# A change to a kernel

A Trainium2 kernel in raw Bass. Each change is traced through the code before it is run; then its result is given, and at the end why.

## The inputs

From the reference program:

~~~python
D_MODEL = 1024
BATCH = 1
SEQ = 256
DEPTH = 2
DEC_BATCH = 8
DEC_SEQ = 4
PAST_LEN = 2048
PAGE_SIZE = 128
POOL_WINDOWS = (2, 4, 8, 16)
N_POOL_GROUPS = len(POOL_WINDOWS)
POOL_GROUP = D_MODEL // 8
POOL_W = N_POOL_GROUPS * POOL_GROUP
POOL_STATE = max(POOL_WINDOWS) - 1
ATT_GROUPS = ((128, 1), (512, 4), (2048, 16))
N_ATT_GROUPS = len(ATT_GROUPS)
HEAD_DIM = 64
HEADS_PER_GROUP = D_MODEL // 128
N_ATT_HEADS = N_ATT_GROUPS * HEADS_PER_GROUP
GROUP_W = HEADS_PER_GROUP * HEAD_DIM
QKV_W = N_ATT_GROUPS * GROUP_W
ATT_OUT_W = GROUP_W
N_BRANCH = 2
IN_COLS = POOL_W + 3 * QKV_W + N_BRANCH * D_MODEL
Q_BLOCK = 128
ALIBI_MAX = 8.0
D_FF = ((8 * D_MODEL // 3 + 255) // 256) * 256
N_EXPERTS = 8
TOP_K = 2
D_FF_EXPERT = 7 * D_MODEL // 2
MOE_BLOCK_ROWS = 512
N_DENSE = (DEPTH + 1) // 2
N_MOE = DEPTH // 2
RMS_EPS = 1e-6
NEG_INF = -1e30
kernel_name = 'hybrid_pool_dilated_attn_decoder_step'
~~~

The reference program's inputs, by name, type and shape:

~~~text
x_prompt: float32 [1, 256, 1024]
x_sample: float32 [8, 4, 1024]
state_pool: float32 [2, 8, 15, 512]
cache_kv_g0: float32 [2, 8, 128, 2, 8, 64]
cache_kv_g1: float32 [2, 8, 512, 2, 8, 64]
cache_kv_g2: float32 [2, 8, 2048, 2, 8, 64]
norm_attn: float32 [2, 1024]
w_in: float32 [2, 1024, 7168]
q_norm: float32 [2, 64]
k_norm: float32 [2, 64]
w_pool: float32 [2, 4, 128, 128]
pool_scale: float32 [2, 512]
w_branch_pool: float32 [2, 512, 1024]
w_branch_attn: float32 [2, 512, 1024]
w_out: float32 [2, 1024, 1024]
norm_ffn: float32 [2, 1024]
w1_dense: float32 [1, 1024, 2816]
w3_dense: float32 [1, 1024, 2816]
w2_dense: float32 [1, 2816, 1024]
router_w: float32 [1, 1024, 8]
router_b: float32 [1, 8]
we_gate: float32 [1, 8, 1024, 3584]
we_up: float32 [1, 8, 1024, 3584]
we_down: float32 [1, 8, 3584, 1024]
~~~

## The kernel

This version passes the check below. Parts that the changes do not touch are left out, as marked.

~~~python
import numpy as np
from contextlib import ExitStack
import concourse.bass as bass
from concourse import mybir
from concourse.alu_op_type import AluOpType as ALU
F32 = mybir.dt.float32
I32 = mybir.dt.int32
U32 = mybir.dt.uint32
F32R = mybir.dt.float32r
ACT = mybir.ActivationFunctionType
AX = mybir.AxisListType
PART = 128
D = 1024
KT = D // PART
SEQ, DB, DS = 256, 8, 4
NS = DB * DS
T = SEQ + NS
LAYERS = 2
H, HD, G = 8, 64, 3
GW = H * HD
J = GW // PART
QKV = G * GW
HEADS = G * H
QUAD = 32
POOL_W = 512
PG = POOL_W // PART
IN_COLS = POOL_W + 3 * QKV + 2 * D
# ... lines 28 to 34 left out
NE, FE = 8, 3584
# ... lines 36 to 39 left out
CH = 2048
RING = 5
SRING = 2
UNIT, UNITS_HELD = 512, 24
HB = 2
BH = DB // HB
ROWS = BH * DS * H
TT = ((0, 128), (128, 128), (256, 32))
SLOTS = 96
SB = SLOTS // QUAD
BLOCKS = 3
EW = (384, 512)
EA = (0, EW[0])
EXTRA = NE * (BLOCKS - 1)
ITEMS = NE + EXTRA
LOW, HIGH = 41216, 11984
SLOPES = np.exp2(-8.0 * np.arange(1, G * H + 1) / (G * H)).astype(np.float32).reshape(G, H)
def shape_constants():
# ... lines 58 to 61 left out
    keys = np.arange(SEQ)[None, :]
    for at, g, d in ((0, 0, 2 * p - keys), (SEQ, 0, 2 * p + 1 - keys), (2 * SEQ, 1, 2 * (p - f)), (2 * SEQ + PART, 2, 2 * (p - f))):
# ... lines 64 to 78 left out
        for half in range(HB):
# ... lines 80 to 101 left out
def value_loads():
    out = [(kind, n) for kind, n, x in V_STEPS if x == 0]
    for gate in range(1, KT):
        i = out.index(("G", gate))
        if out[i - 1][0] == "V":
# ... lines 107 to 115 stand in the diff
    def at(self, L, n):
        return self.before + L * self.layer + n
class Banks:
    def __init__(self):
        self.where, self.uses, self.turn = {}, [0] * 8, {}
    def put(self, name, pool=tuple(range(8))):
        n = self.turn.get(pool, 0)
        self.turn[pool] = n + 1
# ... lines 124 to 130 stand in the diff
NU = len(UNITS)
BLOCK_AT, BLOCK_W = (0, 256, 384), (256, 128, 128)
ACT_SCALED = 2
K_STORES = [(g, tt) for g in range(G) for tt in range(3) if (g, tt) != (0, 0)]
def cache_tiles():
    out = [(0, b, 0, b, None) for b in range(BH)]
    for g in (1, 2):
        for t in range(DS):
            out += [(1 + DS * (g - 1) + t, b, g, b, t) for b in range(BH)]
    return out
TILES = cache_tiles()
# ... lines 142 to 158 stand in the diff
for _i in range(3):
    AFTER[16 + 2 * _i] = [("bc", 4 * _i + _x) for _x in range(4)]
    AFTER.setdefault(KEY_FACTORS_AT[_i], []).extend([("bc", 12 + 4 * _i + _x) for _x in range(4)])
ROW_TILES = {31: [("kt", 0), ("vt", 0)], 32: [("vt", 1)], 34: [("kt", 1)], 35: [("kt", 2), ("vt", 2)]}
for _n, _kinds in ROW_TILES.items():
# ... lines 164 to 167 left out
def section_pre():
    js = [(("x", tt, 0), None) for tt in range(3)] + [(("gain", 0), None)]
    return js + [(("x", tt, 1), None) for tt in range(3)]
def column_job(n):
    return ("z", n) if n < 24 else ("zv", n - 24)
def branch_tiles(i):
# ... lines 174 to 179 stand in the diff
        if n == 2:
            js.append((("ssq", 0), (3,)))
        if n in (2, 14):
            js.append((("hs", n // 12), SUMS))
        js.append((column_job(n), SIX))
        js += [(job, SIX) for job in AFTER.get(n, [])]
        if n == SCORES_AT:
            js += [(("S", 0, he), SUMS) for he in range(2)]
# ... lines 188 to 206 stand in the diff
            if (gate, x) == (KT - 1, 1):
                js.append((("ex", 1), KPOOL))
        if gate == 0:
            js += [(("pt", 1), KPOOL), (("pn", 1), KPOOL)]
        elif gate == EX0_GATE:
            js.append((("ex", 0), KPOOL))
# ... lines 213 to 216 left out
def section_dense():
    js = [(("ssq", 1), None)]
# ... lines 219 to 221 left out
def section_moe_prep():
    js = [(("rl", 0), (0,))] + [(("xt", tt, hf), (1, 2, 3, 4, 5, 7)) for hf in range(2) for tt in range(3)]
# ... lines 224 to 226 left out
GATE_BANKS, UP_BANKS, PAIR, FOUR, ALL = (0, 1, 2), (3, 4, 5), (6, 7), (6, 7, 4, 5), tuple(range(8))
# ... lines 228 to 233 left out
def section_moe_item(before, ahead, extra=False):
    js = [(("eg", 0, r), GATE_BANKS) for r in range(SB)]
# ... lines 236 to 244 left out
        b.turn, start = {}, list(b.uses)
        b.where = {}
        for job, pool in section:
# ... lines 248 to 251 left out
N_IN = (IN_COLS - 2 * D) // 256
N_CACHE = 2 * HB * (1 + 2 * BH)
N_MERGE = 3 * KT // 2 + KT // 2
N_ATT = N_IN + N_CACHE + N_MERGE
N_UP, N_DOWN = 2 * (FF // 256), FT // 2
N_DENSE = N_UP + N_DOWN
# ... lines 258 to 261 left out
    at, out, held = 0, [], []
# ... lines 263 to 269 left out
        at = (at + n) % UNITS_HELD
    assert at == 0
    return out
E_CHUNKS = expert_chunks()
E_SEMS = N_EXPERT // 2
C_CACHE, C_MERGE, C_UP, C_DOWN = N_IN, N_IN + N_CACHE, N_ATT, N_ATT + N_UP
# ... lines 276 to 280 left out
KINDS = chunk_kinds()
C_OF = [c for c, kind in enumerate(KINDS) if kind == "W"]
W_OF = {c: w for w, c in enumerate(C_OF)}
NW_LAYER, NW_ATT = len(C_OF), sum(kind == "W" for kind in KINDS[:N_ATT])
NW = NW_LAYER + NW_ATT
# ... lines 286 to 292 stand in the diff
def build(nc, io):
    plans = plan([("pre", section_pre()), ("att", section_attention()), ("dense", section_dense())])
# ... lines 295 to 297 left out
    mplans = plan([("prep", section_moe_prep() + section_four(0, UP_BANKS)), ("first", section_moe_item(False, True)),
# ... lines 299 to 301 left out
    with ctx:
        sem = lambda name: ctx.enter_context(nc.semaphore(name))
# ... lines 304 to 307 left out
        def take(n, at=None):
# ... lines 309 to 312 left out
        def view(at, *shape):
            n = int(np.prod(shape))
            assert at + n <= LOW or LOW <= at and at + n <= LOW + HIGH, (at, n)
            flat = low_part[:, at:at + n] if at < LOW else high_part[:, at - LOW:at - LOW + n]
            if len(shape) == 1:
                return flat
            names = "abcd"[:len(shape)]
            kw = {names[i]: shape[i] for i in range(1, len(shape))}
            return flat.rearrange(f"p ({' '.join(names)}) -> p {' '.join(names)}", **kw)
# ... lines 322 to 327 left out
        def strided(base, skip, *dims):
            return bass.AP(base.tensor, base.offset + skip, [list(base.ap[0])] + [list(d) for d in dims])
        ring_at = take(RING * CH)
        ws_at = take(SRING * 2 * CH)
# ... lines 332 to 376 left out
        qT, kT = view(q_at, 12, T), view(k_at, 12, T)
# ... lines 378 to 393 left out
        q_all = view(strips_at, 12, BH, DS, H)
        q_one_at = strips_at + 12 * ROWS
        q_one = view(q_one_at, 2 * J, BH * DS, 32)
        assert 12 * ROWS + 2 * J * BH * DS * 32 <= place["at"] - strips_at
        s_probs = [view(p_at + 480 * i, G, 160) for i in range(HB)]
        sp_at = [p_at + 960, v_at]
        sp_all = [view(a, BH, DS * H) for a in sp_at]
        sp_one = [view(a + ROWS, 2, BH * DS, 32) for a in sp_at]
        sp_new = [view(a + ROWS + 1024, G, ROWS) for a in sp_at]
# ... lines 403 to 408 stand in the diff
        assert pool_at == att_at + J * T
        branch_split = [split_view("pool_branch_split", strips_at + KT * T, 2, 4, T), split_view("att_branch_split", v_at, 2, 4, T)]
# ... lines 411 to 468 left out
        def slot(c):
            return slots[c % RING]
        def expert_chunk(c):
            at, n, _ = E_CHUNKS[c]
# ... lines 473 to 482 left out
        router_scaled = sem("router_gains_applied")
        rows_copied = sem("router_rows_copied")
# ... lines 485 to 490 stand in the diff
        ident_loaded = sem("identity_loaded")
        x_loaded = [sem(f"x_columns_loaded{hf}") for hf in range(2)]
        half_loaded = sem("half_chunk_loaded")
        tables_loaded = sem("tables_loaded")
        first_half = sem("first_half_chunk_ready")
        first_high = sem("first_half_chunk_high")
        sq_sum = Tally(sem("squares_added"), 2 * (KT - 1))
        gate_scaled = Tally(sem("gate_scaled"), 2 * KT)
        gate_ready = Tally(sem("gate_ready"), 2 * KT)
        hs_biased = Tally(sem("head_sums_biased"), 2)
        head_root = Tally(sem("head_root_ready"), 2)
# ... lines 502 to 506 left out
        gain_ready = Tally(sem("gain_ready"), 2)
        sq_ready = Tally(sem("squares_ready"), 16)
        rstd_ready = Tally(sem("rstd_ready"), 2)
        xn_ready = Tally(sem("xn_ready"), KT)
        win_ready = Tally(sem("window_ready"), 1 + 2 + 3 + 4)
        mean_ready = Tally(sem("mean_ready"), 2 * PG)
        hsq_ready = Tally(sem("head_squares_ready"), 24)
        hrstd_ready = Tally(sem("head_rstd_ready"), 2)
# ... lines 515 to 521 stand in the diff
        ml_ready = Tally(sem("merged_low_ready"), KT)
        hh_ready = sem("hidden_high_ready")
        silu_ready = sem("up_silu_ready")
# ... lines 525 to 529 left out
        max_ready = Tally(sem("max_ready"), 16)
        exp_ready = Tally(sem("exp_ready"), 16)
        rden_ready = Tally(sem("rden_ready"), 16)
        p_ready = Tally(sem("probs_ready"), 16 - 2 * ACT_SCALED)
        p_first = Tally(sem("first_probs_ready"), 2 * ACT_SCALED)
        scored = Tally(sem("cache_chunk_scored"), (NQ - 1) * HB)
        s_max = Tally(sem("s_max_ready"), HB)
        s_exp = Tally(sem("s_exp_ready"), HB)
        s_rden = Tally(sem("s_rden_ready"), HB)
        s_p = Tally(sem("s_probs_ready"), HB)
        merged_ready = Tally(sem("merged_ready"), KT)
# ... lines 541 to 563 left out
            def ps(self, job):
                return psum[:, self.bank(job), :]
# ... lines 566 to 568 left out
            def wait_full(self, e, job):
                b, u = self.where[job]
                e.wait_ge(full[b], self.base(b) + u + 1)
            def wait_read(self, e, job):
                b, u = self.where[job]
                e.wait_ge(free[b], self.base(b) + u + 2)
# ... lines 575 to 594 left out
        def wait_chunk(e, L, c):
            e.wait_ge(loaded[c % RING], 16 * (L * dmas_until(N_LAYER, c % RING) + dmas_until(c + 1, c % RING)))
# ... lines 597 to 600 left out
        def wait_cache_slot(e, L, S, m):
            q = m // BH - CACHE_SLOTS // BH
            if q >= 0:
                half, n = q // NQ, q % NQ
                if n == NQ - 1:
                    S.wait_full(e, ("ss", half))
                else:
                    e.wait_ge(scored.sem, scored.at(L, half * (NQ - 1) + n + 1))
# ... lines 609 to 611 left out
        def through_extras(e, item, at_end=None):
            e.wait_ge(flags_ready, 1)
            items = e.value_load(flags_i[0:1, 2, EXTRA - 1:EXTRA], min_val=NE, max_val=ITEMS)
            with e.If(items > NE):
                with e.Fori(0, EXTRA) as x:
                    flag = e.value_load(flags_i[0:1, 0, bass.ds(x, 1)], min_val=0, max_val=1)
                    seq = e.value_load(flags_i[0:1, 1, bass.ds(x, 1)], min_val=NE, max_val=ITEMS - 1)
                    with e.If(flag > 0):
# ... lines 620 to 636 stand in the diff
            e.dma_start(ident, io["const_a"][:, 0:PART]).then_inc(ident_loaded, 16)
            def columns(w, a):
                return w.rearrange("(k p) n -> p k n", p=PART)[:, :, a:a + 256]
            for hf in range(2):
                for tt, (a, n) in enumerate(TT):
                    src = io["x_prompt"][0, a:a + n, :] if tt < 2 else io["x_sample"].rearrange("b t d -> (b t) d")
                    half = slice(D // 2 * hf, D // 2 * (hf + 1))
                    e.dma_start(x_raw[0:n, tt, half], src[:, half]).then_inc(x_loaded[hf], 16)
# ... lines 645 to 647 left out
            def send(L, c, parts):
                assert len(parts) == DMAS[c]
                before = L * N_LAYER + c - RING
                if before >= 0:
# ... lines 652 to 659 stand in the diff
                for c in range(N_IN):
                    if (L, c) == (0, 0):
                        continue
                    send(L, c, [(view(slot(c), KT, 256), columns(io["w_in"][L], 256 * c))])
                    if (L, c) == (0, RING - 1):
                        e.dma_start(view(const_at + PART, const_end - const_at - PART), io["const_a"][:, PART:])\
                            .then_inc(tables_loaded, 16)
                def send_cache(c):
                    kv, half, n = CACHE_ORDER[c] // (HB * NQ), CACHE_ORDER[c] // NQ % HB, CACHE_ORDER[c] % NQ
                    b0 = half * BH
                    if n == 0:
                        src = io["cache_kv_g0"][L, b0:b0 + BH, :, kv].rearrange("b m h d -> m b (h d)")
                    else:
# ... lines 673 to 684 stand in the diff
                    c += 1
                for i in range(KT // 2):
                    dst = view(slot(c), 2, 4, 256)
                    send(L, c, [(dst[:, b], columns(io[name][L], 256 * i))
                                for b, name in enumerate(("w_branch_pool", "w_branch_attn"))])
# ... lines 690 to 705 left out
            e.wait_ge(split_used, NW_LAYER + W_OUT)
            e.dma_start(view(moe_const_at, 128 * (1 + SB) + 3 + SB), io["const_m"]).then_inc(moe_small, 16)
            e.wait_ge(lo_ready, NW)
            e.wait_ge(v_stored, LAYERS * 16 * len(K_STORES))
            e.wait_ge(u_stored, LAYERS * 16 * U_STORES)
            e.wait_ge(copied, LAYERS * 16)
            for i in range(K_HOMES):
                e.wait_ge(k_stored[i], LAYERS * 16 * (len(K_STORES) // K_HOMES))
            def send_item(ex, seq):
                down = io["we_down"][0, ex].rearrange("(f p) n -> p f n", p=PART)
                for c in range(N_EXPERT):
                    at, n, last_held = E_CHUNKS[c]
                    if isinstance(seq, int) and seq == 0 and at + n > RING * CH:
                        e.wait_ge(split_used, NW)
                    e.wait_ge(expert_used, seq * N_EXPERT + N_EXPERT + last_held + 1)
                    if c < 4 * KT:
                        g, b, k = c // (2 * KT), c // KT % 2, c % KT
                        dst, src = expert_chunk(c), io[("we_gate", "we_up")[b]][0, ex, 128 * k:128 * (k + 1), 4 * EA[g]:4 * EA[g] + n]
                    else:
                        i = c - 4 * KT
                        dst, src = expert_chunk(c).rearrange("p (f n) -> p f n", f=2), down[:, 2 * i:2 * i + 2, :]
                    e.dma_start(dst, src).then_inc(expert_loaded[c % E_SEMS], 16)
            for i in range(NE):
                send_item(i, i)
            def store_y(tt):
                a, n = TT[tt]
                dst = io["y_prompt"][0, a:a + n, :] if tt < 2 else io["y_sample"].rearrange("b t d -> (b t) d")
                e.dma_start(dst, x_tok[0:n, tt, :]).then_inc(y_stored, 16)
# ... lines 734 to 746 left out
        def _(e):
            done = []
            def signal(r, inc):
                if inc is not None:
                    r.then_inc(inc, 1)
                elif done:
                    r.then_inc(done.pop(0), 1)
            def mm(out, lhsT, rhs, start, stop, inc=None, mixed=False):
                signal(e.matmul(out, lhsT, rhs, start=start, stop=stop, skip_group_check=mixed), inc)
# ... lines 756 to 758 left out
            def turn(out, in_, inc=None):
# ... lines 760 to 774 left out
            def chunk(L, w):
                e.wait_ge(lo_ready, L * NW_LAYER + w + 1)
# ... lines 777 to 801 left out
            def attention(L):
# ... lines 803 to 855 left out
                def scores(v):
                    j, qt = UNITS[v]
                    for he in range(2):
                        S.wait_free(e, ("S", v, he))
                    for g in range(G):
                        at, w = BLOCK_AT[g], BLOCK_W[g]
                        for he in range(2):
                            p = slice(64 * he, 64 * he + 64)
                            keys = kT[p, 4 * g + j, 0:SEQ]
                            mm(S.ps(("S", v, he))[:, at:at + w], tile_tokens(qT[p, 4 * g + j, 0:SEQ], qt),
                               tile_tokens(keys, qt) if g else keys, True, True,
                               full[S.bank(("S", v, he))] if g == G - 1 else None)
# ... lines 868 to 877 stand in the diff
                    for job in AFTER.get(n, []):
                        kind, i = job[0:2]
# ... lines 880 to 918 left out
                def values(v):
# ... lines 920 to 922 left out
                    for he in range(2):
                        S.wait_read(e, ("T", v, he))
# ... lines 925 to 939 left out
                def turn_cache(half, n):
                    job = ("kT", half, n)
                    tile = cache_tile(0, half, n)
                    S.wait_free(e, job)
                    for j in range(J):
                        turn(S.ps(job)[:, 128 * j:128 * (j + 1)], tile[:, 128 * j:128 * (j + 1)],
                             full[S.bank(job)] if j == J - 1 else None)
                    release(n)
# ... lines 948 to 954 stand in the diff
                               q_all[:, 4 * g + j].rearrange("p b t h -> p (b t h)"), kT[:, 4 * g + j, SEQ:T],
                               g == 0 and j == 0, False, mixed=True)
# ... lines 957 to 964 stand in the diff
                            inc = None
                            if (j, b) == (J - 1, BH - 1):
# ... lines 967 to 974 stand in the diff
                        job = (name, half)
                        S.wait_free(e, job)
# ... lines 977 to 1007 stand in the diff
                    S.wait_read(e, ("OS", half))
                    for j in range(J):
                        mm(S.ps(job)[:, 16 * j:16 * (j + 1)], o_own[:, 128 * j:128 * (j + 1)], pick, True, True,
                           full[S.bank(job)] if j == J - 1 else None)
                def cache_values(v):
                    half = v // NQ
                    job = ("OS", half)
                    if v % NQ == 0:
                        S.wait_free(e, job)
                        S.wait_read(e, ("pt", half))
                        S.wait_read(e, ("pn", half))
                        for g in range(G):
                            mm(S.ps(job), sp_new[half][0:NS, g, :], v_tok[0:NS, 2, g, :], g == 0, False, mixed=True)
                    for n in range(v % NQ * BH, (v % NQ + 1) * BH):
                        _, _, g, b, t = TILES[n]
# ... lines 1023 to 1146 left out
            def item(i, seq, kind):
                I = item_sec(seq, kind)
                ahead = kind in ("first", "steady")
                rows = xe_all[:, 0 if kind == "extra" else i]
# ... lines 1151 to 1194 left out
                for k in range(KT):
# ... lines 1196 to 1199 left out
                    if kind == "steady" and i == 4:
                        item_sec(0, "first").wait_read(e, ("xa", 1, k))
# ... lines 1202 to 1238 left out
        def _(e):
            def copy(S, job, out, in_):
                S.wait_full(e, job)
                S.freed(e.activation(out, in_, ACT.Copy), job)
# ... lines 1243 to 1248 left out
            def raw_high(L, k):
                e.activation(xn_split[:, 0, k, :], xT[:, k, :], ACT.Copy, scale=gain[:, k:k + 1]).then_inc(xh_ready.sem, 1)
            def first_halves(h):
# ... lines 1252 to 1256 left out
                e.activation(w_split[0][:, 0, half], view(slot(0), CH)[:, half], ACT.Copy).then_inc(first_high if h == 0 else hi_ready, 1)
            def split_high(L, w):
                c, gw = C_OF[w], L * NW_LAYER + w
                wait_chunk(e, L, c)
                if gw >= SRING:
                    e.wait_ge(split_used, gw - SRING + 1)
                e.activation(w_split[gw % SRING][:, 0, :], view(slot(c), CH), ACT.Copy).then_inc(hi_ready, 1)
            at = 0
            for name in ("norm_attn", "norm_ffn", "pool_scale"):
                src = io[name].rearrange("l (k p) -> (l k) p", p=PART)
                e.dma_start(gain_raw[at:at + src.shape[0], :], src).then_inc(gains_loaded, 16)
                at += src.shape[0]
            for name in ("q_norm", "k_norm"):
                for he in range(2):
                    e.dma_start(gain_raw[at:at + LAYERS, 64 * he:64 * he + 64], io[name]).then_inc(gains_loaded, 16)
# ... lines 1272 to 1281 left out
            def attention(L):
# ... lines 1283 to 1310 left out
                def scale(u):
                    e.wait_ge(rden_ready.sem, rden_ready.at(L, u + 1))
                    e.activation(probs[u % 4], probs[u % 4], ACT.Copy, scale=stats[:, 32 + u:33 + u]).then_inc(p_first.sem, 1)
                for n in range(37):
# ... lines 1315 to 1331 left out
                    for job in AFTER.get(c, []):
                        if job[0] == "vt":
# ... lines 1334 to 1350 stand in the diff
                        for he in range(2):
                            copy(S, ("T", v, he), probsT[he], S.ps(("T", v, he)))
# ... lines 1353 to 1367 stand in the diff
                    for x in range(2):
                        job = (f"g{n % 2}", n // 2 * 2 + x)
# ... lines 1370 to 1372 left out
                        if (n, x) == (KT - 1, 1):
                            S.wait_read(e, ("ex", 1))
                            e.activation(branch_split[1][:, 0], attT, ACT.Copy).then_inc(bh_ready.sem, 1)
                    if n == 0:
                        place_probs(e, L, S, 1)
                    elif n == 2:
                        S.wait_read(e, ("yp", PG - 1))
                        e.activation(branch_split[0][:, 0], poolT, ACT.Copy).then_inc(bh_ready.sem, 1)
# ... lines 1381 to 1396 left out
            def merge_high(e, L, c):
                e.wait_ge(merged_ready.sem, merged_ready.at(L, c + 1))
                e.activation(merged_split[0][:, c, :], merged[:, c, :], ACT.Copy).then_inc(mh_ready.sem, 1)
            def sample_exp(e, L, half):
                e.wait_ge(s_max.sem, s_max.at(L, half + 1))
                flat = s_probs[half].rearrange("p g k -> p (g k)")
                e.activation(flat, flat, ACT.Exp, bias=stats[:, half:half + 1],
                             accum_out=stats[:, 16 + half:17 + half]).then_inc(s_exp.sem, 1)
            def place_probs(e, L, S, half):
                job = ("pt", half)
                S.wait_full(e, job)
                e.wait_ge(zeroed.sem, zeroed.at(L, 4))
                ps = S.ps(job)
                e.activation(sp_all[half].rearrange("p b r -> p (b r)"), ps[:, 0:128], ACT.Copy)
                for g in (1, 2):
                    one = view(sp_at[half] + ROWS + 512 * (g - 1), 512)
                    r = e.activation(strided(one, 0, (128, BH), (32 + H, DS), (1, H)),
                                     ps[:, 128 * g:128 * (g + 1)].rearrange("p (b t h) -> p b t h", b=BH, t=DS), ACT.Copy)
                S.freed(r, job)
            def ffn():
# ... lines 1417 to 1419 left out
                def hidden_high(f):
                    S.wait_read(e, ("fb", f))
                    e.activation(hid_split[:, 0, f, :], hid[f % 4], ACT.Copy).then_inc(hh_ready, 1)
# ... lines 1423 to 1454 left out
            e.wait_ge(split_used, NW)
# ... lines 1456 to 1495 left out
        def _(e):
            def copy(S, job, out, in_):
                S.wait_full(e, job)
                S.freed(e.tensor_copy(out, in_), job)
            def split_low(L, w):
                c, gw = C_OF[w], L * NW_LAYER + w
                e.wait_ge(hi_ready, gw + 1)
                s = w_split[gw % SRING]
                e.tensor_tensor(s[:, 1, :], view(slot(c), CH), s[:, 0, :].bitcast(F32), ALU.subtract).then_inc(lo_ready, 1)
# ... lines 1505 to 1559 left out
            def attention(L):
# ... lines 1561 to 1576 left out
                def mean(g):
                    steps = sum(range(1, g + 2))
                    e.wait_ge(win_ready.sem, win_ready.at(L, steps))
# ... lines 1580 to 1590 left out
                def biased(u):
                    v, he = u // 2, u % 2
# ... lines 1593 to 1607 left out
                rows = 0
                for n in range(37):
# ... lines 1610 to 1633 left out
                    for job in AFTER.get(c, []):
# ... lines 1635 to 1654 left out
                        elif kind == "kt":
                            count = TT[job[2]][1]
                            if rows >= K_HOMES:
                                e.wait_ge(k_stored[rows % K_HOMES], 16 * (L * (len(K_STORES) // K_HOMES) + rows // K_HOMES))
                            copy(S, job, k_tok[rows % K_HOMES][0:count], S.ps(job)[0:count])
                            rows += 1
                    if factors_first and splits:
                        split_low(L, n // 2 + 3)
                    if c in MEAN_AT:
                        mean(MEAN_AT.index(c))
# ... lines 1665 to 1683 stand in the diff
                        j, qt = UNITS[v - 1]
                        if v == 1:
                            for i in range(K_HOMES):
                                e.wait_ge(k_stored[i], 16 * (len(K_STORES) // K_HOMES) * (L + 1))
                        copy(S, ("O", v - 1), tile_tokens(attT[:, j, 0:SEQ], qt),
# ... lines 1689 to 1705 left out
                def new_probs(half):
                    copy(S, ("pn", half), sp_new[half][0:NS], S.ps(("pn", half))[0:NS, 0:G * 128].rearrange("p (g r) -> p g r", g=G))
                def own_columns(half):
                    S.wait_full(e, ("OS", half))
                    S.freed(e.tensor_tensor(o_own, own_head, S.ps(("OS", half)), ALU.mult), ("OS", half))
                def sample_out(half):
# ... lines 1712 to 1730 stand in the diff
                    e.wait_ge(bh_ready.sem, bh_ready.at(L, b + 1))
                    e.tensor_tensor(branch_split[b][:, 1], src, branch_split[b][:, 0].bitcast(F32), ALU.subtract)\
# ... lines 1733 to 1827 left out
            steps = {"n": 0}
            def step(instruction, wait=True):
                instruction.then_inc(route, 1)
                steps["n"] += 1
                if wait:
                    e.wait_ge(route, steps["n"])
# ... lines 1834 to 1889 left out
            def one_hots_of_four(q):
                for tt in range(3):
                    e.tensor_tensor(onehot[q][:, tt, :].rearrange("p (x r s) -> p x r s", x=4, r=SB),
                                    strided(places, 0, (0, 4), (128, SB), (1, QUAD)),
                                    strided(slot_of, tt * ITEMS + 4 * q, (1, 4), (0, SB), (0, QUAD)), ALU.is_equal).then_inc(m_hot, 1)
# ... lines 1895 to 1998 left out
        def _(e):
# ... lines 2000 to 2012 left out
            def attention(L):
# ... lines 2014 to 2017 left out
                e.dma_start(io["pool_sample"][L, :, 0:STATE - DS, :], io["state_pool"][L, :, DS:STATE, :]).then_inc(copied, 16)
# ... lines 2019 to 2033 left out
                for g in range(PG):
                    src = uflat[:, g, :]
                    if g >= 1:
                        e.wait_ge(mean_ready.sem, mean_ready.at(L, 2 * g))
                    for s in range(g + 1):
                        lo, back = 2 ** (s + 1) - 1, 2 ** s
                        dst = window[n % 2]
# ... lines 2041 to 2044 left out
                        src = dst
# ... lines 2046 to 2056 left out
                e.memset(view(strips_at, 12 * ROWS + 2 * J * BH * DS * 32), 0.0).then_inc(zeroed.sem, 1)
                def scale(u):
                    e.wait_ge(rden_ready.sem, rden_ready.at(L, u + 1))
# ... lines 2060 to 2078 stand in the diff
                    for b in range(2):
                        S.wait_read(e, (("pb", "ab")[b], c))
                    e.tensor_tensor(merged[:, c, :], prod[(2 * c) % 4], prod[(2 * c + 1) % 4], ALU.add)\
# ... lines 2082 to 2088 left out
            def store_rows(L, g, tt, kv, rows, signal):
                a, n = TT[tt]
                if kv == 1 and g and tt < 2:
                    dst = io[f"kv{g}_prompt"][L, 0, :, kv].rearrange("(a r) h d -> r a (h d)", r=2)[tt]
                elif tt == 2:
                    dst = io[f"kv{g}_sample"][L].rearrange("b t v h d -> (b t) v (h d)")[:, kv]
                else:
                    keep = min(SPAN[g], SEQ)
                    a -= SEQ - keep
                    dst = io[f"kv{g}_prompt"][L, 0, a:a + n, kv].rearrange("t h d -> t (h d)")
                e.dma_start(dst, rows[0:n, :]).then_inc(signal, 16)
# ... lines 2100 to 2126 left out
def kernel(**inputs):
# ... lines 2128 to 2133 left out
    io = {n[3:]: nc.dram_tensor(n, a.shape, mybir.dt.from_np(a.dtype), kind="ExternalInput").ap() for n, a in arrays.items()}
    for name, shape in _OUTS:
        io[name] = nc.dram_tensor("out_" + name, shape, F32, kind="ExternalOutput").ap()
# ... lines 2137 to 2139 left out
~~~

## The check

Each version is built for the chip and then run in the instruction-level simulator with its race detector on. The run must end, and the outputs must be finite and agree with the reference within bounds. A version can fail by a data race, a semaphore race, a deadlock, NaN or inf, wrong values, a read of memory that it has not written, or a refusal by the build. The simulator fills memory that was never written with NaN and refuses most reads of bytes that still belong to an earlier tile.

## Change 1, to the kernel above

~~~diff
--- before.py
+++ after.py
@@ -107,9 +107,12 @@
             out[i - 1], out[i] = out[i], out[i - 1]
     return out
 V_LOADS = value_loads()
+GATE_AHEAD = 16
 def chunk_kinds():
     steps = ["W" if kind == "G" else "C" for kind, _ in V_LOADS]
-    return ["W"] * N_IN + ["C"] * (N_CACHE // 2) + steps + ["W"] * (KT + N_DENSE)
+    keys = ["C"] * (N_CACHE // 2)
+    keys.insert(GATE_AHEAD, steps[0])
+    return ["W"] * N_IN + keys + steps[1:] + ["W"] * (KT + N_DENSE)
 class Tally:
     def __init__(self, sem, layer, before=0):
         self.sem, self.layer, self.before = sem, layer, before
@@ -124,7 +127,7 @@
         bank = pool[n % len(pool)]
         self.where[name] = (bank, self.uses[bank])
         self.uses[bank] += 1
-KPOOL, ST_BANKS, O_BANKS, UPOOL, UKPOOL = (0, 1, 2, 3), (5, 4), (6, 7), (0, 1, 2, 3, 4), (6, 7)
+KPOOL, SS_BANKS, O_BANKS, UPOOL, UKPOOL = (0, 1, 2, 3), (5, 6), (7, 6), (0, 1, 2, 3, 4), ((6, 7), (7,))
 def prompt_units():
     return [(j, qt) for j in range(J) for qt in range(2)]
 UNITS = prompt_units()
@@ -142,17 +145,28 @@
 NT = len(TILES)
 NQ = NT // BH
 CACHE_SLOTS = 8
-def copied_by_act(m):
-    left = HB * NT - m
-    return left in (8, 7, 6, 5, 4, 2) or left > 11 and m % 2 == 0
-FIRST_STEP = 2
-def step_tiles(v, part):
-    at = BH * (v - FIRST_STEP) + 2 * part
-    return [m for m in (at, at + 1) if 0 <= m < NT]
-REST = step_tiles(NU, 1)[-1] + 1
+KEY_SLOTS = 2 * (NU + 1)
+KEYS_FROM = (2, 12)
+def key_steps():
+    out = [[] for _ in range(KEY_SLOTS + 1)]
+    for half, first in enumerate(KEYS_FROM):
+        for n in range(BH):
+            out[first + n // 2].append(("turn", half, n))
+        for n in range(NQ):
+            out[min(first + 2 + n, KEY_SLOTS)].append(("score", half, n))
+    return out
+KEY_STEPS = key_steps()
+def turned_ahead():
+    out = [[] for _ in range(KEY_SLOTS)]
+    for at, steps in enumerate(KEY_STEPS[:KEY_SLOTS]):
+        out[at - 1] += [HB_NQ for kind, half, n in steps if kind == "score" and n for HB_NQ in (half * NQ + n,)]
+    out[KEY_SLOTS - 1].append(KEY_STEPS[KEY_SLOTS][0][1] * NQ + KEY_STEPS[KEY_SLOTS][0][2])
+    return out
+TURNED_AHEAD = turned_ahead()
+LAST_TURNED = range(TURNED_AHEAD[-1][-1] + 1, HB * NQ)
 SCORES_AT = 32
 K_HOMES = 4
-MAX_AT, EXP_AT, SCALE_AT, PT_AT = 3, 6, 9, 14
+PT_AFTER = 15
 EX0_GATE = 4
 AFTER = {5: [("ut", 0)], 7: [("ut", 1)], 9: [("st", 0)], 33: [("yp", c) for c in range(PG)]}
 KEY_FACTORS_AT = (27, 28, 30)
@@ -174,6 +188,14 @@
     if i == 0:
         return [("pb", 0), ("pb", 1), ("ab", 0), ("ab", 1)]
     return [(name, 2 * i + x) for x in range(2) for name in ("pb", "ab")]
+def key_jobs(at):
+    out = []
+    for kind, half, n in KEY_STEPS[at]:
+        if kind == "turn":
+            out.append((("kT", half, n), UKPOOL[half]))
+        elif n == 0:
+            out.append((("ss", half), (SS_BANKS[half],)))
+    return out
 def section_attention():
     js = [(("u", c), (4, 5, 6, 7)) for c in range(PG)]
     for n in range(36):
@@ -188,19 +210,14 @@
     for v in range(NU + 1):
         if v + 1 < NU:
             js += [(("S", v + 1, he), UPOOL) for he in range(2)]
-        js += [(("kT", 0, m), UKPOOL) for m in step_tiles(v, 0)]
+        js += key_jobs(2 * v)
         if v >= 1:
             js.append((("O", v - 1), UPOOL))
-        js += [(("kT", 0, m), UKPOOL) for m in step_tiles(v, 1)]
+        js += key_jobs(2 * v + 1)
         if v < NU:
             js += [(("T", v, he), UPOOL) for he in range(2)]
-    for half in range(HB):
-        js.append((("ss", half), ST_BANKS))
-        for n in range(0 if half else REST, NT):
-            js.append((("kT", half, n), KPOOL))
-            if half == 1 and n == PT_AT:
-                js += [(("pt", 0), KPOOL), (("pn", 0), KPOOL)]
-    js += [(("OS", half), O_BANKS) for half in range(HB)]
+    js += [(("pt", 0), KPOOL), (("pn", 0), KPOOL)]
+    js += [(("OS", half), (O_BANKS[half],)) for half in range(HB)]
     for gate in range(KT):
         for x in range(2):
             js.append(((f"g{gate % 2}", gate // 2 * 2 + x), SIX))
@@ -286,7 +303,8 @@
 CACHE_ORDER = {c: n for n, c in enumerate(c for c, kind in enumerate(KINDS) if kind == "C")}
 CACHE_CHUNK = list(CACHE_ORDER)
 W_MERGE, W_BRANCH, W_OUT, W_UP, W_DOWN = N_IN, N_IN + KT, N_IN + 3 * KT // 2, NW_ATT, NW_ATT + N_UP
-DMAS = [1] * (N_IN + N_CACHE + KT) + [2] * (KT // 2) + [1] * (KT // 2 + N_DENSE)
+QUARTERED = [c for c, n in CACHE_ORDER.items() if n < HB * NQ and n % NQ]
+DMAS = [4 if c in QUARTERED else 1 for c in range(N_IN + N_CACHE + KT)] + [2] * (KT // 2) + [1] * (KT // 2 + N_DENSE)
 assert len(DMAS) == N_LAYER
 def dmas_until(n, s):
     return sum(DMAS[c] for c in range(n) if c % RING == s)
@@ -403,6 +421,7 @@
         o_own = view(p_at + 2496, GW)
         free_half = [(L * NW_LAYER + W_MERGE + 1) % SRING for L in range(LAYERS)]
         cacheT = [[view(ws_at + 2 * CH * free_half[L] + GW * i, J, 128) for i in range(CACHE_SLOTS)] for L in range(LAYERS)]
+        keysT = [[view(ws_at + 2 * CH * free_half[L] + CH * i, BH, 4, 4, QUAD) for i in range(2)] for L in range(LAYERS)]
         gate = [view(q_at + T * i, T) for i in range(2 * KT)]
         prod = [view(q_at + T * (2 * KT + i), T) for i in range(4)]
         merged_split = [split_view("merged_high", att_at, KT, T), split_view("merged_low", p_at, KT, T)]
@@ -485,6 +504,7 @@
         rms_done = sem("token_rms_ready")
         rstd_done = sem("token_rstd_ready")
         raw_used = sem("cache_chunk_used")
+        keys_turned = Tally(sem("key_chunk_turned"), HB * (NQ - 1))
         hi_ready = sem("chunk_high_ready")
         lo_ready = sem("chunk_low_ready")
         split_used = sem("split_chunk_used")
@@ -515,7 +535,8 @@
         xh_ready = Tally(sem("xn_high_ready"), 16)
         xl_ready = Tally(sem("xn_low_ready"), 16)
         zeroed = Tally(sem("sample_tiles_zeroed"), 4)
-        filled = Tally(sem("queries_placed"), 16 * HB)
+        rows_placed = Tally(sem("query_rows_placed"), 8 * HB)
+        quarters_placed = Tally(sem("query_quarters_placed"), 16 * HB)
         bh_ready = Tally(sem("branches_high_ready"), 2)
         bl_ready = Tally(sem("branches_low_ready"), 2)
         mh_ready = Tally(sem("merged_high_ready"), KT)
@@ -620,17 +641,22 @@
                         item(x, seq, "extra")
                 if at_end is not None:
                     at_end()
-        def place_queries(e, half, he):
-            at = SEQ + 16 * half
-            p = slice(64 * he, 64 * he + 64)
+        def place_queries(e, L, half):
+            src = qT.rearrange("p (g j) t -> p g j t", g=G)[:, :, :, SEQ + 16 * half:SEQ + 16 * (half + 1)]
+            rows = q_all.rearrange("p (g j) b t h -> p g j (b t) h", g=G)
+            for he in range(2):
+                p = slice(64 * he, 64 * he + 64)
+                for j in range(J):
+                    e.tensor_copy(rows[p, :, j, :, 2 * j + he], src[p, :, j, :]).then_inc(rows_placed.sem, 1)
+                e.wait_ge(rows_placed.sem, rows_placed.at(L, 8 * half + 4 * he + 4))
+        def place_quarters(e, half):
+            src = qT.rearrange("p (g j) t -> p g j t", g=G)[:, 1:G, :, SEQ + 16 * half:SEQ + 16 * (half + 1)]
             for j in range(J):
-                h = 2 * j + he
-                src = qT.rearrange("p (g j) t -> p g j t", g=G)[p, :, j, at:at + 16]
-                e.tensor_copy(q_all.rearrange("p (g j) b t h -> p g j (b t) h", g=G)[p, :, j, :, h], src)\
-                    .then_inc(filled.sem, 1)
-                one = view(q_one_at, 2 * J * BH * DS * 32)[p, :]
-                e.tensor_copy(strided(one, j * BH * DS * 32 + h, (J * BH * DS * 32, 2), (128, BH), (32 + H, DS)),
-                              src[:, 1:G].rearrange("p g (b t) -> p g b t", b=BH)).then_inc(filled.sem, 1)
+                one = view(q_one_at, 2 * J * BH * DS * 32)[QUAD * j:QUAD * (j + 1), :]
+                for x in range(4):
+                    e.activation(strided(one, x * BH * DS * 32 + 2 * j + x // 2, (J * BH * DS * 32, 2), (128, BH), (32 + H, DS)),
+                                 src[QUAD * x:QUAD * (x + 1), :, j, :].rearrange("p g (b t) -> p g b t", b=BH), ACT.Copy)\
+                        .then_inc(quarters_placed.sem, 1)
         block = ctx.enter_context(nc.Block())
         @block.sync
         def _(e):
@@ -652,8 +678,12 @@
                     L0, c0 = divmod(before, N_LAYER)
                     if KINDS[c0] == "W":
                         e.wait_ge(lo_ready, L0 * NW_LAYER + W_OF[c0] + 1)
+                    elif c0 in QUARTERED:
+                        half, n = divmod(CACHE_ORDER[c0], NQ)
+                        e.wait_ge(keys_turned.sem, keys_turned.at(L0, half * (NQ - 1) + n))
                     else:
-                        e.wait_ge(raw_used, L0 * N_CACHE + CACHE_ORDER[c0] + 1)
+                        kv, half, n = CACHE_ORDER[c0] // (HB * NQ), CACHE_ORDER[c0] // NQ % HB, CACHE_ORDER[c0] % NQ
+                        e.wait_ge(raw_used, L0 * HB * (NQ + 1) + (HB + half * NQ + n if kv else half) + 1)
                 for dst, src in parts:
                     e.dma_start(dst, src).then_inc(loaded[c % RING], 16)
             def send_attention(L):
@@ -673,12 +703,17 @@
                         g, t = 1 + (n - 1) // DS, (n - 1) % DS
                         src = io[f"cache_kv_g{g}"][L, b0:b0 + BH].rearrange(
                             "b (m r) v h d -> m r b v (h d)", r=DIL[g])[:, t, :, kv]
-                    send(L, c, [(view(slot(c), BH, 512), src)])
-                for c in range(C_CACHE, C_CACHE + N_CACHE // 2):
-                    send_cache(c)
-                c = C_CACHE + N_CACHE // 2
-                for kind, n in V_LOADS:
-                    if kind == "V":
+                    if c in QUARTERED:
+                        dst = view(slot(c), BH, 4, 128)
+                        src = src.rearrange("(k s) b (i d) -> i s b k d", k=4, i=4)
+                        send(L, c, [(dst[QUAD * i:QUAD * (i + 1)], src[i]) for i in range(4)])
+                    else:
+                        send(L, c, [(view(slot(c), BH, 512), src)])
+                c = C_CACHE
+                keys = [("K", q) for q in range(HB * NQ)]
+                keys.insert(GATE_AHEAD, V_LOADS[0])
+                for kind, n in keys + V_LOADS[1:]:
+                    if kind in "KV":
                         send_cache(c)
                     else:
                         send(L, c, [(view(slot(c), KT, 256), columns(io["w_in"][L], IN_COLS - 2 * D + n % 2 * D + 256 * (n // 2)))])
@@ -868,10 +903,10 @@
                 first_tiles()
                 for c in range(2, PG):
                     column_tile(("u", c), c)
-                e.wait_ge(tables_loaded, 16)
                 for n in range(36):
                     if n == 2:
                         ssq(L, S, 0)
+                        e.wait_ge(tables_loaded, 16)
                     column_tile(column_job(n), PG + n)
                     if 5 <= n < 26 and n % 4 == 1:
                         head_sums(n - 5)
@@ -948,7 +983,8 @@
                 def score_new(half):
                     job = ("ss", half)
                     S.wait_free(e, job)
-                    e.wait_ge(filled.sem, filled.at(L, 16 * (half + 1)))
+                    e.wait_ge(rows_placed.sem, rows_placed.at(L, 8 * (half + 1)))
+                    e.wait_ge(quarters_placed.sem, quarters_placed.at(L, 16 * (half + 1)))
                     for g in range(G):
                         for j in range(J):
                             mm(S.ps(job)[:, 160 * g + 128:160 * (g + 1)],
@@ -957,8 +993,11 @@
                 def score_chunk(q):
                     half, n0 = q // NQ, q % NQ * BH
                     job = ("ss", half)
-                    for n in range(n0, n0 + BH):
-                        S.wait_read(e, ("kT", half, n))
+                    if n0:
+                        e.wait_ge(keys_turned.sem, keys_turned.at(L, half * (NQ - 1) + q % NQ))
+                    else:
+                        for n in range(BH):
+                            S.wait_read(e, ("kT", half, n))
                     for j in range(J):
                         for n in range(n0, n0 + BH):
                             _, _, g, b, t = TILES[n]
@@ -967,8 +1006,9 @@
                                 inc = full[S.bank(job)] if n == NT - 1 else scored.sem
                             qs = (q_all[:, j, b].rearrange("p t h -> p (t h)") if g == 0
                                   else q_one[:, 4 * (g - 1) + j, DS * b + t, :])
-                            mm(S.ps(job)[32 * b:32 * b + 32, 160 * g:160 * g + 128], qs,
-                               cacheT[L][(BH * q + b) % CACHE_SLOTS][:, j, :], False, (n0 + BH, j) == (NT, J - 1), inc, mixed=True)
+                            keys = keysT[L][q % 2][:, b, :, j, :] if n0 else cacheT[L][(BH * q + b) % CACHE_SLOTS][:, j, :]
+                            mm(S.ps(job)[32 * b:32 * b + 32, 160 * g:160 * g + 128], qs, keys, False,
+                               (n0 + BH, j) == (NT, J - 1), inc, mixed=True)
                 def turn_s_probs(half):
                     e.wait_ge(s_p.sem, s_p.at(L, half + 1))
                     for name, lo, n in (("pt", 0, 128), ("pn", 128, NS)):
@@ -977,31 +1017,28 @@
                         for g in range(G):
                             turn(S.ps(job)[0:n, 128 * g:128 * (g + 1)], s_probs[half][:, g, lo:lo + n],
                                  full[S.bank(job)] if g == G - 1 else None)
-                LAG = 2
-                def cache_step(m):
-                    if m < HB * NT:
-                        turn_cache(m // NT, m % NT)
-                    if m in (LAG, NT + LAG + BH - 1):
-                        score_new(m // NT)
-                    if m >= LAG and (m - LAG) % BH == BH - 1:
-                        score_chunk((m - LAG) // BH)
-                    if m == NT + PT_AT:
-                        turn_s_probs(0)
+                def key_steps_at(at):
+                    for kind, half, n in KEY_STEPS[at]:
+                        if kind == "turn":
+                            turn_cache(half, n)
+                            continue
+                        if n == 0:
+                            score_new(half)
+                        score_chunk(half * NQ + n)
+                        if half * NQ + n == PT_AFTER:
+                            turn_s_probs(0)
                 for v in range(NU + 1):
                     if v + 1 < NU:
                         scores(v + 1)
-                    for m in step_tiles(v, 0):
-                        cache_step(m)
+                    key_steps_at(2 * v)
                     if v == 1:
                         S.wait_read(e, ("vt", 2, 2))
                     if v >= 1:
                         values(v - 1)
-                    for m in step_tiles(v, 1):
-                        cache_step(m)
+                    key_steps_at(2 * v + 1)
                     if v < NU:
                         turn_probs(v)
-                for m in range(REST, HB * NT + LAG):
-                    cache_step(m)
+                key_steps_at(KEY_SLOTS)
                 def gather_heads(half):
                     job = ("ex", half)
                     S.wait_free(e, job)
@@ -1334,17 +1371,18 @@
                             _, g, tt = job
                             count = TT[tt][1]
                             copy(S, job, v_tok[0:count, tt, g, :], S.ps(job)[0:count])
-                def cache_copy(m):
-                    if copied_by_act(m):
-                        wait_cache_slot(e, L, S, m)
-                        copy(S, ("kT", m // NT, m % NT), cacheT[L][m % CACHE_SLOTS], S.ps(("kT", m // NT, m % NT))
-                             .rearrange("p (j m) -> p j m", j=J))
+                def cache_copies(at):
+                    for kind, half, n in KEY_STEPS[at]:
+                        if kind == "turn":
+                            m = half * NT + n
+                            wait_cache_slot(e, L, S, m)
+                            copy(S, ("kT", half, n), cacheT[L][m % CACHE_SLOTS],
+                                 S.ps(("kT", half, n)).rearrange("p (j m) -> p j m", j=J))
                 scale(0)
                 scale(1)
                 for v in range(NU + 1):
                     for he in range(2):
-                        for m in step_tiles(v, he):
-                            cache_copy(m)
+                        cache_copies(2 * v + he)
                         if v + 1 < NU:
                             soften(2 * (v + 1) + he)
                     if v < NU:
@@ -1353,15 +1391,16 @@
                     if v + 1 < ACT_SCALED:
                         for he in range(2):
                             scale(2 * (v + 1) + he)
+                    if v == 1:
+                        e.wait_ge(zeroed.sem, zeroed.at(L, 1))
+                        place_quarters(e, 0)
+                    if v == NU - 2:
+                        S.wait_full(e, ("ss", 0))
+                        place_quarters(e, 1)
                 e.wait_ge(v_stored, 16 * len(K_STORES) * (L + 1))
-                for m in range(REST, HB * NT):
-                    cache_copy(m)
-                    if m == NT + EXP_AT:
-                        sample_exp(e, L, 0)
-                    if m == NT + PT_AT + 2:
-                        place_probs(e, L, S, 0)
-                    if m == HB * NT - 11:
-                        split_high(L, W_MERGE)
+                sample_exp(e, L, 0)
+                split_high(L, W_MERGE)
+                place_probs(e, L, S, 0)
                 sample_exp(e, L, 1)
                 for n in range(KT):
                     split_high(L, W_MERGE + n + 1)
@@ -1665,19 +1704,22 @@
                     if c == SCORES_AT:
                         biased(0)
                         biased(1)
-                def cache_copy(m):
-                    if not copied_by_act(m):
-                        wait_cache_slot(e, L, S, m)
-                        copy(S, ("kT", m // NT, m % NT), cacheT[L][m % CACHE_SLOTS], S.ps(("kT", m // NT, m % NT))
-                             .rearrange("p (j m) -> p j m", j=J))
+                def turn_keys(q):
+                    half, n = q // NQ, q % NQ
+                    c = CACHE_CHUNK[q]
+                    wait_chunk(e, L, c)
+                    e.wait_ge(split_used, L * NW_LAYER + W_MERGE)
+                    wait_cache_slot(e, L, S, BH * q)
+                    e.transpose(keysT[L][q % 2].rearrange("p b k x s -> p (b k x s)"), view(slot(c), CH))\
+                        .then_inc(keys_turned.sem, 1)
                 for v in range(NU + 1):
                     for he in range(2):
                         if v + 1 < NU:
                             biased(2 * (v + 1) + he)
                         if he == 1 and v + 1 < NU:
                             inverted(2 * (v + 1))
-                        for m in step_tiles(v, he):
-                            cache_copy(m)
+                        for q in TURNED_AHEAD[2 * v + he]:
+                            turn_keys(q)
                     if v + 1 < NU:
                         inverted(2 * (v + 1) + 1)
                     if v >= 1:
@@ -1712,19 +1754,15 @@
                     at = SEQ + 16 * half
                     copy(S, ("ex", half), attT[:, :, at:at + 16], S.ps(("ex", half))[:, 0:64].rearrange("p (j s) -> p j s", j=J))
                 e.wait_ge(v_stored, 16 * len(K_STORES) * (L + 1))
-                for m in range(REST, HB * NT):
-                    cache_copy(m)
-                    if m == NT + MAX_AT - 1:
-                        S.wait_full(e, ("ss", 0))
-                        place_queries(e, 1, 1)
-                    if m == NT + MAX_AT:
+                for q in LAST_TURNED:
+                    turn_keys(q)
+                    if q == LAST_TURNED[0]:
                         softmax_bias(0)
-                    if m == NT + SCALE_AT:
+                    elif q == LAST_TURNED[1]:
                         softmax_scale(0)
-                    if m == NT + PT_AT + 1:
+                        split_low(L, W_MERGE)
+                    elif q == LAST_TURNED[2]:
                         new_probs(0)
-                    if m == HB * NT - 8:
-                        split_low(L, W_MERGE)
                 softmax_bias(1)
                 softmax_scale(1)
                 def branch_low(b, src):
@@ -2060,19 +2098,17 @@
                     e.tensor_scalar(probs[u % 4], probs[u % 4], stats[:, 32 + u:33 + u], 1.0,
                                     ALU.mult, ALU.mult).then_inc(p_ready.sem, 1)
                 e.wait_ge(zeroed.sem, zeroed.at(L, 1))
-                for he in range(2):
-                    place_queries(e, 0, he)
-                    e.wait_ge(filled.sem, filled.at(L, 8 * he + 8))
+                place_queries(e, L, 0)
                 for u in range(2 * ACT_SCALED, 2 * NU):
                     scale(u)
+                S.wait_full(e, ("ss", 0))
+                place_queries(e, L, 1)
                 S.wait_read(e, ("O", NU - 1))
                 e.wait_ge(v_stored, 16 * len(K_STORES) * (L + 1))
                 for a in sp_at:
                     e.memset(view(a + ROWS, 1024), 0.0).then_inc(zeroed.sem, 1)
                 e.memset(stats[:, 46:47], 0.0).then_inc(zeroed.sem, 1)
                 e.wait_ge(zeroed.sem, zeroed.at(L, 4))
-                S.wait_full(e, ("ss", 0))
-                place_queries(e, 1, 0)
                 for c in range(KT):
                     if c == 0:
                         S.wait_full(e, ("ss", 1))
~~~

### Trace

1. Inventory, in diff order.
- `chunk_kinds`, `GATE_AHEAD`: the first gate chunk moves in among the key chunks.
- Bank pools: `SS_BANKS` (5,6), `O_BANKS` (7,6), `UKPOOL` split per half.
- `KEY_STEPS`, `TURNED_AHEAD`, `LAST_TURNED` replace the old step schedule; `key_jobs` and `section_attention` change the bank plan.
- `QUARTERED`, `DMAS`: four DMAs for some key chunks.
- `keysT`: new views in the free half of `w_split`.
- Semaphores: `keys_turned` is new; `rows_placed`, `quarters_placed` replace `filled`.
- `place_queries` (GpSimd) and `place_quarters` (ScalarE) split the query placement.
- Sync: new release waits, quartered load order.
- PE: `tables_loaded` wait moved; `score_new`, `score_chunk`, `key_steps_at`.
- ScalarE: `cache_copies`, quarters, early `split_high`.
- VectorE: `turn_keys` by transpose, new tail.
- GpSimd: rows of half 1 placed earlier.

2. Schedule by hand. NU=8, BH=4, NT=36, NQ=9, KEY_SLOTS=18. Half 0 turns at slots 2,3 and scores n=0..8 at 4..12. Half 1 turns at 12,13, scores n=0..3 at 14..17, and n=4..8 all at 18. `TURNED_AHEAD[4]` is q=1, `[11]` is q=8, `[14..16]` are q=10,11,12, and `[17]` takes q=13. `LAST_TURNED` is 14..17. Every q other than 0 and 9 is turned once: 16 increments, equal to `HB * (NQ - 1)`. `score_chunk` waits `half*8 + n`, so q=10 waits 9, which is its own increment.

3. Does the transposed layout match the queries? The DMA puts key 32k+s, feature 128i+d at partition 32i+s, column (b,k,d). The Trainium skill says a VectorE transpose works on independent 32×32 blocks. With d=32x+a, partition 32i+a at [b,k,x,s] then holds feature 128i+32x+a of key 32k+s. `[:, b, :, j, :]` lists keys as 32k+s, in order, with j as x. `place_quarters` writes partitions `QUAD*j` from `src[QUAD*x...]`, which is feature 128j+32x+a, at block x and column `2*j + x//2`. Head number is (128j+32x)/64 = 2j+x//2. The t stride 32+H puts it at row t*H+h. Layout and head agree.

4. Are the unusual operands legal? The ScalarE copies start at partitions 0/32/64/96, with output shape [32,2,4,4] from SBUF to SBUF: single input, so the two-input quadrant warning does not apply. The `keys` operand is [128,4,32] against a [32,128] output: 128 columns either way, an access pattern with later dims along the partition. Whether the builder compares shapes rather than counts is not printed; this stays as residual doubt. The source of each quarter DMA is [32,4,4,128], four dims.

5. Does `keysT[q % 2]` overwrite data in use? It spans 2048 words, equal to cacheT slots 4(q%2) to 4(q%2)+3. q=2: `wait_cache_slot` with m=8 gives 0, waiting scored 1, so chunk 0 has been read. q=10: m=40 gives 8, the n==NQ-1 branch, full of ss 0. q=17: m=68 gives 15, half 1 n=6, waiting scored 15. The prior split in that half is chunk W_MERGE-1, closed by `e.wait_ge(split_used, L * NW_LAYER + W_MERGE)`. `split_high(W_MERGE)` uses the opposite half, and W_MERGE+1 follows `sample_exp(e, L, 1)`, hence all scoring.

6. Ring release. `raw_used` now rises once per PE-turned key chunk (2) and once per value chunk (18): 20 = `HB * (NQ + 1)` per layer; V half 0 n=0 waits 3, its own. The body of `release` is left out; its argument is still n with four tiles per chunk. Quartered chunks wait `half*8+n`, matching step 2. Four DMAs share `loaded[slot]`, but `wait_chunk` uses the full sum and no later load of that slot starts before release, so partial counts cannot satisfy it. The gate chunk sits at index 16 both in `KINDS` and in the send list, if `V_LOADS[0]` is a gate; `V_STEPS` is not printed.

7. Can the engines wait in a circle? VectorE q=2 at v=2 waits scored q=0, which PE issues at slot 4 after `scores(3)`. That needs rows (GpSimd, before its scales) and quarters (ScalarE at the end of v=1, after T(1)). Middle: q=8 at v=5, he=1 waits scored 7 entries, q=6 at slot 10, PE v=5 before values. Last: PE slot 14 needs rows of half 1, which GpSimd places after `scale(15)`. That needs rden 16, which VectorE produces at v=6 from scores PE issued at v=6. ScalarE places the half 1 quarters at the end of v=6 after ss 0 is full at slot 12. No edge comes back from PE v=7.

8. The tail. VectorE turns 14, does `softmax_bias(0)`, turns 15, scales, splits low, turns 16, then `new_probs(0)`. PE scores 13,14,15 and then `turn_s_probs(0)`, which waits on the scaling. Turn 16 needs only scored 14. `split_low(W_MERGE)` needs `split_high`, which follows `sample_exp(0)` on ScalarE. The gate chunk is loaded before K16. No cycle.

9. Overwriting queries for half 1: both GpSimd and ScalarE wait full of ss 0 first, so PE has read half 0. q_one zeros: ScalarE waits `zeroed.at(L, 1)`. `place_quarters` at v=1 reads all of qT's sample columns; the writer and its semaphore are left out. ScalarE has already consumed scores built after the last key factors, and the query factors come at 16..20, well before 27..30.

10. Banks. ss 0 in 5, ss 1 in 6, kT of half 1 in 7 and OS in 7 then 6. `key_jobs` is called in PE's issue order around S, O and T, and slot 18 holds no job needing a bank. OS 1 waits for ss 1 to be freed. `start` occurs only at g=0, j=0 over all 128 rows, so one clear covers the bank and each later region overwrites once and then adds.

11. Moved wait: `ssq(L, S, 0)` now precedes `e.wait_ge(tables_loaded, 16)`. If its ones operand lies in the tables, this races. `ident_loaded` covers only the first 128 columns; the definition of `ssq` and its operand are left out. Head sums, from n=5, still follow the wait. The printed lines show no fault here, though it is not closed.

12. Weighing. No printed line produces a failure. The riskiest new access is the VectorE write of `keysT` over keys that PE still reads, closed by `wait_cache_slot(e, L, S, BH * q)`. The doubts left are the unseen operand of `ssq`, ahead of the builder's view of the three-dimensional moving operand. The forecast is a pass.

Verdict before the run: it passes the check (chance of passing: 68 in 100).

### Result

The version passed the check. It also gave the right result on a Trainium2 chip.

## Why change 1 passed

A near version failed with a data race:

~~~text
RaceCondition: Serialization hazard (Pool instruction with Q7 core 0 reading SBUF partitions 64-79 then Pool instruction with Q7 core 4 reading SBUF partitions 64-79): the earlier instruction is Pool instruction #64 and engine Pool is only synchronized with Pool instructions through #56 when the current instruction issues; two Q7 cores both reading, or both writing, the same 16 SBUF partitions at the same time can corrupt data and hang the Pool engine (seen on trn2 hardware). Make the Pool engine wait for the earlier instruction's completion before it issues the current one.
Earlier instruction:
[cut]
~~~

From that version to this one (the hunks that bear on the fault; one other is left out):

~~~diff
--- before.py
+++ after.py
@@ -536,5 +536,6 @@
         xl_ready = Tally(sem("xn_low_ready"), 16)
         zeroed = Tally(sem("sample_tiles_zeroed"), 4)
-        filled = Tally(sem("queries_placed"), 24 * HB)
+        rows_placed = Tally(sem("query_rows_placed"), 8 * HB)
+        quarters_placed = Tally(sem("query_quarters_placed"), 16 * HB)
         bh_ready = Tally(sem("branches_high_ready"), 2)
         bl_ready = Tally(sem("branches_low_ready"), 2)
@@ -641,5 +642,5 @@
                 if at_end is not None:
                     at_end()
-        def place_queries(e, half):
+        def place_queries(e, L, half):
             src = qT.rearrange("p (g j) t -> p g j t", g=G)[:, :, :, SEQ + 16 * half:SEQ + 16 * (half + 1)]
             rows = q_all.rearrange("p (g j) b t h -> p g j (b t) h", g=G)
@@ -647,5 +648,6 @@
                 p = slice(64 * he, 64 * he + 64)
                 for j in range(J):
-                    e.tensor_copy(rows[p, :, j, :, 2 * j + he], src[p, :, j, :]).then_inc(filled.sem, 1)
+                    e.tensor_copy(rows[p, :, j, :, 2 * j + he], src[p, :, j, :]).then_inc(rows_placed.sem, 1)
+                e.wait_ge(rows_placed.sem, rows_placed.at(L, 8 * half + 4 * he + 4))
         def place_quarters(e, half):
             src = qT.rearrange("p (g j) t -> p g j t", g=G)[:, 1:G, :, SEQ + 16 * half:SEQ + 16 * (half + 1)]
@@ -655,5 +657,5 @@
                     e.activation(strided(one, x * BH * DS * 32 + 2 * j + x // 2, (J * BH * DS * 32, 2), (128, BH), (32 + H, DS)),
                                  src[QUAD * x:QUAD * (x + 1), :, j, :].rearrange("p g (b t) -> p g b t", b=BH), ACT.Copy)\
-                        .then_inc(filled.sem, 1)
+                        .then_inc(quarters_placed.sem, 1)
         block = ctx.enter_context(nc.Block())
         @block.sync
@@ -2096,9 +2099,9 @@
                                     ALU.mult, ALU.mult).then_inc(p_ready.sem, 1)
                 e.wait_ge(zeroed.sem, zeroed.at(L, 1))
-                place_queries(e, 0)
+                place_queries(e, L, 0)
                 for u in range(2 * ACT_SCALED, 2 * NU):
                     scale(u)
                 S.wait_full(e, ("ss", 0))
-                place_queries(e, 1)
+                place_queries(e, L, 1)
                 S.wait_read(e, ("O", NU - 1))
                 e.wait_ge(v_stored, 16 * len(K_STORES) * (L + 1))
~~~

The easiest place to break was the GpSimd queue around `place_queries`. Its `he=1` copies start at partition 64. Counted from that start partition, as the message counts, core 0 then reads 64-79, while an instruction starting at 0 over all partitions has core 4 reading 64-79. Queue order does not separate cores; the Trainium skill's GPSIMD page states that for stale reads, and the message states it for two cores sharing 16 partitions.

The line that holds is `e.wait_ge(rows_placed.sem, rows_placed.at(L, 8 * half + 4 * he + 4))`. For L=0, half 0 waits for 4, then 8, before GpSimd goes on.

The near version lacked it. Its GpSimd was synchronized through #56 when #64 was still open: eight instructions, as many as the copies of one call. The later instruction is cut from the message; likely it is the first `scale(u)`, whose `tensor_scalar` reads the `probs` tile. The kernel before the change had `e.wait_ge(filled.sem, filled.at(L, 8 * he + 8))` there.

The separate semaphore matters too: the near version's `filled` was also raised by ScalarE's quarter copies, so a GpSimd wait on it could have been met by those (not run).

The trace in hindsight. No step decided the real risk: steps 7 and 9 order rows against PE, but the wait inside `place_queries` and the Q7 cores were not examined. Steps 2, 5, 7 and 8 do close the key-buffer and cycle risks; their counts hold (16 turns, scored 1, 15 and 14).

Step 10 is false: "slot 18 holds no job needing a bank". With `PT_AFTER = 15`, q=15 is scored at slot 18 and `turn_s_probs(0)` fills `pt` and `pn`; the plan lists these after the loop, so the order still agrees. Step 9 is false in one phrase: `place_quarters(e, 0)` at v=1 does not read all of qT's sample columns, but the 16 of half 0, in groups 1 and 2 only; its ordering argument does not depend on that.

Steps 6 (`V_STEPS`, `release`), 9 (the writer of `qT`) and 11 (`ssq`) rested on left-out lines. The pass settles, for the checker, step 4's operand shape and step 11's moved wait; the right result on the chip agrees.

To carry over. When GpSimd instructions starting at partition 64 are followed by ones starting at 0, find the completion wait or an explicit drain between them, and check that no other engine's increments of the wait's semaphore can stand in for those of GpSimd's own copies.
